# A change to a kernel

A Trainium2 kernel in Tile. Each change is traced through the code before it is run; then its result is given, and at the end why.

## The inputs

From the reference program:

~~~python
D_MODEL = 1024
BATCH = 1
SEQ = 1024
DEPTH = 1
CHUNK = 64
N_MIXERS = 3
N_LAYERS_A = len(range(0, DEPTH, N_MIXERS))
N_LAYERS_B = len(range(1, DEPTH, N_MIXERS))
N_LAYERS_C = len(range(2, DEPTH, N_MIXERS))
RMS_EPS = 1e-6
D_FF = 4 * D_MODEL
CONV_W = 4
GDN_DK = 128
GDN_DV = 128
GDN_HEADS = D_MODEL // GDN_DK
GDN_QK = GDN_HEADS * GDN_DK
GDN_V = GDN_HEADS * GDN_DV
GDN_CONV_CH = 2 * GDN_QK + GDN_V
GDN_IN = GDN_CONV_CH + GDN_V + 2 * GDN_HEADS
S5_GROUP = 16
S5_GROUPS = D_MODEL // S5_GROUP
S5_STATE = 64
M2_INNER = 2 * D_MODEL
M2_HEAD_DIM = 64
M2_HEADS = M2_INNER // M2_HEAD_DIM
M2_GROUPS = 8
M2_HPG = M2_HEADS // M2_GROUPS
M2_STATE = 128
M2_BC = M2_GROUPS * M2_STATE
M2_CONV_CH = M2_INNER + 2 * M2_BC
M2_IN = M2_INNER + M2_CONV_CH + M2_HEADS
kernel_name = "hybrid_gdn_s5_ssd_trunk"
~~~

The reference program's inputs, by name, type and shape:

~~~text
x: float32 [1, 1024, 1024]
norm_mix_g: float32 [1, 1024]
norm_mlp_g: float32 [1, 1024]
mlp_w1: float32 [1, 1024, 4096]
mlp_w2: float32 [1, 4096, 1024]
gdn_w_in: float32 [1, 1024, 4112]
gdn_conv_w: float32 [1, 4, 3072]
gdn_a_log: float32 [1, 8]
gdn_dt_bias: float32 [1, 8]
gdn_o_norm_g: float32 [1, 128]
gdn_w_out: float32 [1, 1024, 1024]
s5_w_in: float32 [0, 1024, 1024]
s5_lam_re: float32 [0, 64, 64]
s5_lam_im: float32 [0, 64, 64]
s5_log_dt: float32 [0, 64]
s5_b_re: float32 [0, 64, 64, 16]
s5_b_im: float32 [0, 64, 64, 16]
s5_c_re: float32 [0, 64, 16, 64]
s5_c_im: float32 [0, 64, 16, 64]
s5_d: float32 [0, 1024]
s5_w_out: float32 [0, 1024, 2048]
m2_w_in: float32 [0, 1024, 6176]
m2_conv_w: float32 [0, 4, 4096]
m2_conv_b: float32 [0, 4096]
m2_dt_bias: float32 [0, 32]
m2_a_log: float32 [0, 32]
m2_d: float32 [0, 32]
m2_norm_g: float32 [0, 2048]
m2_w_out: float32 [0, 2048, 1024]
final_norm_g: float32 [1024]
~~~

## The kernel

This version passes the check below. Lines that stand in the diff are not repeated here, as marked.

~~~python
from contextlib import ExitStack
import concourse.bass as bass
import concourse.tile as tile
from concourse import mybir
from concourse.masks import make_identity
from concourse._compat import with_exitstack
F32 = mybir.dt.float32
F32R = mybir.dt.float32r
AF = mybir.ActivationFunctionType
ALU = mybir.AluOpType
P = 128
T = 1024
D = 1024
KT = D // P
NT = T // P
H = 8
# ... lines 17 to 22 stand in the diff
    tc: tile.TileContext,
    x, g_mix, g_mlp, w1, w2, w_in, conv_w, a_log, dt_bias, g_o, w_out, g_fin,
    out,
):
    nc = tc.nc
    MUL, ADD, SUB = ALU.mult, ALU.add, ALU.subtract
    x = x[0]
    out = out[0]
    w_in = w_in[0]
    w_out = w_out[0]
# ... lines 33 to 39 stand in the diff
    def ps_gemm(name):
        return ps.tile([P, T], F32, tag="gemm", name=name, bufs=2)
    def ps_tp(name):
        return ps.tile([P, 512], F32, tag="tp", name=name, bufs=2)
    ident = const.tile([P, P], F32, tag="ident", name="ident")
# ... lines 45 to 51 stand in the diff
    gm = const.tile([P, H, NT], F32, tag="gm", name="gm")
    grow_d = dram.tile([H, T], F32, tag="grow_d", name="grow_d")
    def rsqrt_pool(dst, src, n):
        nc.gpsimd.tensor_tensor(out=dst, in0=src, in1=mhalf[:, :n], op=ALU.pow)
    def split(h_ap, l_ap, src, eng):
        if eng == "act":
            nc.scalar.copy(h_ap, src)
        elif eng == "pool":
            nc.gpsimd.tensor_scalar(out=h_ap, in0=src, scalar1=1.0, scalar2=1.0, op0=MUL, op1=MUL)
# ... lines 61 to 82 stand in the diff
        rsqrt_pool(ss[:, 1:2], ss[:, 0:1], 1)
        nc.vector.scalar_tensor_tensor(out=hs, in0=src, scalar=ss[:, 1:2], in1=g_bc, op0=MUL, op1=MUL)
        for q in range(2):
            tp = ps_tp(f"tpn_{name}_{q}")
            for j in range(4):
                kt = 4 * q + j
                nc.tensor.transpose(tp[:, j * P : j * P + P], hs[:, kt * P : kt * P + P], ident)
            dh = dstT[:, 0, 4 * q : 4 * q + 4, t * P : t * P + P]
            dl = dstT[:, 1, 4 * q : 4 * q + 4, t * P : t * P + P]
            tv = tp.rearrange("p (j m) -> p j m", m=P)
            nc.scalar.copy(dh, tv)
            nc.vector.tensor_tensor(out=dl, in0=tv, in1=dh.bitcast(F32), op=SUB)
# ... lines 95 to 112 stand in the diff
        nc.sync.dma_start(nea, a_log.partition_broadcast(P))
        nc.scalar.activation(nea, nea, AF.Exp)
        rab = sp.tile([P, KT, 16], F32, tag="rab", name="rab")
        nc.sync.dma_start(rab, w_in[:, 4096:4112].rearrange("(kt p) m -> p kt m", p=P))
        wab = sp.tile([P, KT, 32], F32R, tag="wab", name="wab")
        split(wab[:, :, 0:16], wab[:, :, 16:32], rab, "dve")
        pab = ps_gemm("pab")
        for half in range(2):
            o = pab[0:32, half * 512 : half * 512 + 512]
            for kt in range(KT):
                for hl in range(2):
                    nc.tensor.matmul(o, wab[:, kt, :], xT[:, hl, kt, half * 512 : half * 512 + 512],
                                     start=(kt == 0 and hl == 0), stop=(kt == KT - 1 and hl == 1))
        abT = sp.tile([32, T], F32, tag="abT", name="abT")
        nc.scalar.copy(abT, pab[0:32, :])
        tab = ps_tp("tab")
        for t in range(NT):
            nc.tensor.transpose(tab[:, t * 32 : t * 32 + 32], abT[:, t * P : t * P + P], ident[0:32, 0:32])
        ab2 = sp.tile([P, NT, 32], F32, tag="ab2", name="ab2")
        nc.scalar.copy(ab2.rearrange("p t c -> p (t c)"), tab[:, 0 : NT * 32])
        tt = sp.tile([P, NT, 16], F32, tag="tt", name="tt")
        nc.vector.tensor_tensor(out=tt, in0=ab2[:, :, 0:16], in1=ab2[:, :, 16:32], op=ADD)
        nc.vector.tensor_tensor(out=tt[:, :, 0:8], in0=tt[:, :, 0:8],
                                in1=dtb.unsqueeze(1).broadcast_to([P, NT, H]), op=ADD)
        nc.vector.tensor_scalar(out=tt[:, :, 8:16], in0=tt[:, :, 8:16], scalar1=-1.0, scalar2=0.0, op0=MUL, op1=ADD)
        ea = sp.tile([P, NT, 16], F32, tag="ea", name="ea")
        ua = sp.tile([P, NT, 16], F32, tag="ua", name="ua")
        la = sp.tile([P, NT, 16], F32, tag="la", name="la")
        ra = sp.tile([P, NT, 16], F32, tag="ra", name="ra")
        nc.vector.tensor_scalar(out=ea, in0=tt, scalar1=-1.0, scalar2=0.0, op0=MUL, op1=ADD)
        nc.vector.tensor_tensor(out=ea, in0=ea, in1=tt, op=ALU.max)
        nc.scalar.activation(ea, ea, AF.Exp, scale=-1.0)
        nc.vector.tensor_scalar(out=ua, in0=ea, scalar1=1.0, scalar2=0.0, op0=ADD, op1=ADD)
        nc.scalar.activation(la, ua, AF.Ln)
        nc.vector.scalar_tensor_tensor(out=ea, in0=ua, scalar=-1.0, in1=ea, op0=ADD, op1=SUB)
        nc.vector.reciprocal(ra, ua)
        nc.vector.tensor_tensor(out=ea, in0=ea, in1=ra, op=MUL)
        nc.vector.tensor_tensor(out=la, in0=la, in1=ea, op=SUB)
        nc.vector.scalar_tensor_tensor(out=la, in0=tt, scalar=0.0, in1=la, op0=ALU.max, op1=ADD)
        gg = sp.tile([P, H, NT], F32, tag="gg", name="gg")
        nc.vector.scalar_tensor_tensor(out=gg.rearrange("p h t -> p t h"), in0=la[:, :, 0:8], scalar=-1.0,
                                       in1=nea.unsqueeze(1).broadcast_to([P, NT, H]), op0=MUL, op1=MUL)
        up = sp.tile([P, P], F32, tag="up", name="up")
        nc.gpsimd.memset(up, 1.0)
        nc.gpsimd.affine_select(out=up, in_=up, pattern=[[1, P]], compare_op=ALU.is_ge, fill=0.0,
                                base=0, channel_multiplier=-1)
        nc.vector.tensor_scalar(out=up[0:64, :], in0=up[0:64, :], scalar1=-1.0, scalar2=0.0, op0=ADD, op1=ADD)
        lo = sp.tile([P, P], F32, tag="lo", name="lo")
        hi = sp.tile([P, P], F32, tag="hi", name="hi")
        nc.vector.memset(lo, 0.0)
        nc.vector.memset(hi, 0.0)
        nc.vector.memset(lo[0:64, :], 1.0)
        nc.vector.memset(hi[64:128, :], 1.0)
        pg = ps_tp("pg")
        gv = gg.rearrange("p h t -> p (h t)")
        for i, m in enumerate((up, lo, hi)):
            nc.tensor.matmul(pg[:, i * 64 : i * 64 + 64], m, gv, start=True, stop=True)
        gs = sp.tile([P, 3, 64], F32, tag="gs", name="gs")
        nc.vector.tensor_copy(gs.rearrange("p a b -> p (a b)"), pg[:, 0:192])
        nc.vector.tensor_copy(gm.rearrange("p h t -> p (h t)"), gs[:, 1])
        nc.vector.scalar_tensor_tensor(out=nb, in0=gs[:, 0].rearrange("p (h t) -> p h t", t=NT), scalar=-1.0,
                                       in1=la[:, :, 8:16].rearrange("p t h -> p h t"), op0=MUL, op1=SUB)
        nc.vector.tensor_tensor(out=kd.rearrange("p h t -> p (h t)"), in0=gs[:, 2],
                                in1=nb.rearrange("p h t -> p (h t)"), op=ADD)
        nc.scalar.activation(kd, kd, AF.Exp)
        nc.vector.tensor_tensor(out=cd.rearrange("p h t -> p (h t)"), in0=gs[:, 1], in1=gs[:, 2], op=ADD)
        nc.scalar.activation(cd, cd, AF.Exp)
        tg = ps_tp("tg")
        nc.tensor.transpose(tg[0:64, 0:P], gs[:, 0], ident)
        gT = sp.tile([64, P], F32, tag="gT", name="gT")
        nc.vector.tensor_copy(gT, tg[0:64, 0:P])
        nc.sync.dma_start(grow_d.rearrange("h (t i) -> (h t) i", i=P), gT)
    gdn = tc.tile_pool(name="gdn", bufs=1)
    gp = gdn.__enter__()
    def conv_silu(pt, ct, name):
        r = gp.tile([P, T], F32, tag="conv", name=f"conv_{name}", bufs=3)
        w = lambda i: pvec[:, i * 24 + ct : i * 24 + ct + 1]
        nc.scalar.activation(r, pt, AF.Copy, scale=w(3))
        for s in (1, 2, 3):
            nc.vector.scalar_tensor_tensor(out=r[:, s:], in0=pt[:, : T - s], scalar=w(3 - s), in1=r[:, s:],
                                           op0=MUL, op1=ADD)
        nc.scalar.activation(r, r, AF.Silu)
        return r
    def decay_rows(h, name):
        gbc = gp.tile([P, NT, P], F32, tag="gbc", name=f"gbc_{name}", bufs=1)
        nc.sync.dma_start(gbc.rearrange("p c i -> p (c i)"), grow_d[h].partition_broadcast(P))
        dm = gp.tile([P, NT, P], F32, tag="dm", name=f"dm_{name}", bufs=2)
        nc.gpsimd.affine_select(out=dm, in_=gbc, pattern=[[0, NT], [1, P]], compare_op=ALU.is_ge, fill=-1e30,
                                base=0, channel_multiplier=-1)
        for c in range(NT):
# ... lines 203 to 214 stand in the diff
            tp = ps_tp(f"tpk{h}_{q}")
            for j in range(4):
                c = 4 * q + j
                nc.tensor.transpose(tp[:, j * P : j * P + P], kc[:, c * P : c * P + P], ident)
            nc.scalar.copy(kn[:, 4 * q : 4 * q + 4, :].rearrange("p c d -> p (c d)"), tp)
        for c in range(NT):
            nc.scalar.activation(sq, kn[:, c, :], AF.Square, accum_out=ssk[:, 0, c : c + 1])
# ... lines 222 to 234 stand in the diff
                c = 4 * q + j
                nc.tensor.matmul(tp[:, j * P : j * P + P], kT[:, c, :], kT[:, c, :], start=True, stop=True)
            s = slice(4 * q, 4 * q + 4)
            nc.vector.tensor_tensor(out=X[:, s, :].rearrange("p c d -> p (c d)"), in0=tp,
                                    in1=dm[:, s, :].rearrange("p c d -> p (c d)"), op=MUL)
        nc.gpsimd.tensor_tensor(out=kn, in0=kn, in1=kd[:, h, :].unsqueeze(2).broadcast_to([P, NT, P]), op=MUL)
        return kT, kn, X
    def invert(p, Xs):
        ud = dram.tile([2, 4, NT, 32, 32], F32, tag="ud", name=f"ud{p}", bufs=2)
# ... lines 244 to 250 stand in the diff
                nc.sync.dma_start(ud[e, b].rearrange("c r i -> r c i"), Xs[e][r, :, r])
# ... lines 252 to 269 stand in the diff
            nc.vector.transpose(Y[32:64, :, 32:64], X[32:64, :, 32:64])
            nc.vector.transpose(Y[64:96, :, 0:32], X[64:96, :, 64:96])
            p1 = ps_tp(f"p1_{p}_{e}").rearrange("p (c a) -> p c a", a=64)
            for c in range(NT):
                for q in range(2):
                    a, b = 64 * q, 64 * q + 32
                    nc.tensor.matmul(p1[b : b + 32, c, 0:32], X[a : a + 32, c, b : b + 32], Y[a : a + 32, c, 0:32],
                                     start=True, stop=True)
            s1 = gp.tile([P, NT, 32], F32, tag="s1", name=f"s1_{p}_{e}", bufs=1)
            for q in range(2):
                b = 64 * q + 32
                nc.scalar.copy(s1[b : b + 32], p1[b : b + 32, :, 0:32])
            p2 = ps_tp(f"p2_{p}_{e}").rearrange("p (c a) -> p c a", a=64)
            for c in range(NT):
                for q in range(2):
                    a, b = 64 * q, 64 * q + 32
                    nc.tensor.matmul(p2[a : a + 32, c, 0:32], s1[b : b + 32, c, :], X[b : b + 32, c, b : b + 32],
                                     start=True, stop=True)
            for q in range(2):
                a, b = 64 * q, 64 * q + 32
                nc.scalar.activation(X[a : a + 32, :, b : b + 32], p2[a : a + 32, :, 0:32], AF.Copy, scale=-1.0)
            nc.vector.transpose(Y[32:64, :, 0:32], X[0:32, :, 32:64])
            p3 = ps_tp(f"p3_{p}_{e}").rearrange("p (c a) -> p c a", a=64)
            for c in range(NT):
                nc.tensor.matmul(p3[64:128, c, :], X[0:64, c, 64:128], Y[0:64, c, :], start=True, stop=True)
            s3 = gp.tile([P, NT, 64], F32, tag="s3", name=f"s3_{p}_{e}", bufs=1)
            nc.scalar.copy(s3[64:128], p3[64:128])
            p4 = ps_tp(f"p4_{p}_{e}").rearrange("p (c a) -> p c a", a=64)
# ... lines 298 to 307 stand in the diff
        sq = gp.tile([P, P], F32, tag="sq", name=f"sqq{h}", bufs=1)
        for q in range(2):
            tp = ps_tp(f"tpq{h}_{q}")
            for j in range(4):
                c = 4 * q + j
                nc.tensor.transpose(tp[:, j * P : j * P + P], qc[:, c * P : c * P + P], ident)
            for j in range(4):
                c = 4 * q + j
                nc.scalar.activation(sq, tp[:, j * P : j * P + P], AF.Square, accum_out=ssq[:, c : c + 1])
        nc.vector.tensor_scalar(out=ssq, in0=ssq, scalar1=EPS, scalar2=EPS * P, op0=ADD, op1=MUL)
        for q in range(2):
            tp = ps_tp(f"tpqk{h}_{q}")
            for j in range(4):
                c = 4 * q + j
                nc.tensor.matmul(tp[:, j * P : j * P + P], kT[:, c, :], qc[:, c * P : c * P + P], start=True, stop=True)
            s = slice(4 * q, 4 * q + 4)
            nc.vector.tensor_tensor(out=A[:, s, :].rearrange("p c d -> p (c d)"), in0=tp,
                                    in1=A[:, s, :].rearrange("p c d -> p (c d)"), op=MUL)
        for c in range(NT):
            nc.scalar.activation(gbc[:, c, :], gbc[:, c, :], AF.Exp, bias=gm[:, h, c : c + 1])
        nc.vector.tensor_tensor(out=kT, in0=kT, in1=gbc, op=MUL)
        qv = qc.rearrange("p (c i) -> p c i", i=P)
# ... lines 330 to 338 stand in the diff
            tp = ps_tp(f"tpv{h}_{q}")
            for j in range(4):
                c = 4 * q + j
                nc.tensor.transpose(tp[:, j * P : j * P + P], vc[:, c * P : c * P + P], ident)
# ... lines 343 to 360 stand in the diff
                nc.tensor.matmul(ch[:, 0, :], kgT[:, c, :], S, start=True, stop=True)
                R = gp.tile([P, P], F32, tag="R", name=f"R{h}_{c}", bufs=2)
                nc.vector.tensor_tensor(out=R, in0=V[:, c, :], in1=ch[:, 0, :], op=SUB)
            nc.tensor.matmul(ch[:, 1, :], X[:, c, :], R, start=True, stop=True)
            y = gp.tile([P, P], F32, tag="y", name=f"y{h}_{c}", bufs=2)
            nc.scalar.copy(y, ch[:, 1, :])
            if c < NT - 1:
                nc.tensor.matmul(ch[:, 2, :], kdec[:, c, :], y, start=True, stop=True)
                Sn = gp.tile([P, P], F32, tag="S", name=f"S{h}_{c}", bufs=3)
                if c == 0:
                    nc.vector.tensor_copy(Sn, ch[:, 2, :])
                else:
                    nc.vector.scalar_tensor_tensor(out=Sn, in0=S, scalar=cd[:, h, c : c + 1], in1=ch[:, 2, :],
                                                   op0=MUL, op1=ADD)
            if c > 0:
                nc.tensor.matmul(po, qd[:, c, :], S, start=True, stop=False)
            nc.tensor.matmul(po, A[:, c, :], y, start=(c == 0), stop=True)
            if c < NT - 1:
                S = Sn
            j, q = c % 4, c // 4
            if j == 0:
                on = gp.tile([P, 4, P], F32, tag="on", name=f"on{h}_{q}", bufs=1)
                sso = gp.tile([P, 2, 4], F32, tag="sso", name=f"sso{h}_{q}", bufs=2)
            nc.scalar.copy(on[:, j, :], po)
            sq = gp.tile([P, P], F32, tag="sq", name=f"sqo{h}_{c}", bufs=1)
            nc.scalar.activation(sq, on[:, j, :], AF.Square, accum_out=sso[:, 0, j : j + 1])
            if j == 3:
                nc.vector.scalar_tensor_tensor(out=sso[:, 0], in0=sso[:, 0], scalar=1.0 / P,
                                               in1=ssq[:, 4 * q : 4 * q + 4], op0=MUL, op1=ADD)
                rsqrt_pool(sso[:, 1], sso[:, 0], 4)
                nc.vector.tensor_tensor(out=on, in0=on, in1=sso[:, 1].unsqueeze(2).broadcast_to([P, 4, P]), op=MUL)
                tp = ps_tp(f"tpo{h}_{q}")
                for i in range(4):
                    nc.tensor.transpose(tp[:, i * P : i * P + P], on[:, i, :], ident)
                nc.vector.scalar_tensor_tensor(
# ... lines 396 to 473 stand in the diff
                    acc = oT[:, t, :]
                    y = mp.tile([P, D], F32, tag="y", name=f"y{t}", bufs=2)
                    ss = mp.tile([P, 2], F32, tag="ssf", name=f"ssf{t}", bufs=2)
                    nc.scalar.activation(y, acc, AF.Square, accum_out=ss[:, 0:1])
                    nc.vector.tensor_scalar(out=ss[:, 0:1], in0=ss[:, 0:1], scalar1=1.0 / D, scalar2=EPS,
                                            op0=MUL, op1=ADD)
                    rsqrt_pool(ss[:, 1:2], ss[:, 0:1], 1)
                    nc.vector.scalar_tensor_tensor(out=y, in0=acc, scalar=ss[:, 1:2], in1=gx, op0=MUL, op1=MUL)
                    nc.sync.dma_start(out[t * P : t * P + P, :], y)
_INS = [
    ("x", None), ("norm_mix_g", 0), ("norm_mlp_g", 0), ("mlp_w1", None), ("mlp_w2", None), ("gdn_w_in", None),
    ("gdn_conv_w", 0), ("gdn_a_log", 0), ("gdn_dt_bias", 0), ("gdn_o_norm_g", 0), ("gdn_w_out", None),
    ("final_norm_g", None),
]
def kernel(**inputs):
    import numpy as _np
    import concourse.bacc as _bacc
    import concourse.tile as _tile
    from concourse import mybir as _mybir
    from concourse.bass_utils import run_bass_kernel_spmd as _run
    nc = _bacc.Bacc("TRN2", target_bir_lowering=False, num_devices=1, dynamic_dma_scratch_size=1024)
    arrays, args = {}, []
    for name, layer in _INS:
        a = _np.ascontiguousarray(inputs[name])
        arrays[f"in_{name}_dram"] = a
        ap = nc.dram_tensor(f"in_{name}_dram", a.shape, _mybir.dt.from_np(a.dtype), kind="ExternalInput").ap()
        args.append(ap if layer is None else ap[layer])
    o = nc.dram_tensor("out_0_dram", (1, T, D), _mybir.dt.float32, kind="ExternalOutput").ap()
    with _tile.TileContext(nc) as tc:
        trunk_kernel(tc, *args, o)
    r = _run(nc, [arrays], core_ids=[0])
    return r.results[0]["out_0_dram"]
~~~

## The check

Each version is built for the chip and then run in the instruction-level simulator with its race detector on. The run must end, and the outputs must be finite and agree with the reference within bounds. A version can fail by a data race, a semaphore race, a deadlock, NaN or inf, wrong values, a read of memory that it has not written, or a refusal by the build. The simulator fills memory that was never written with NaN and refuses most reads of bytes that still belong to an earlier tile. Tile gives a tile its slot at its first write; tiles of one tag take their slots in the order in which the code first writes them, while other ready work may be reordered; a deadlock over slots is found when the kernel is built.

## Change 1, to the kernel above

~~~diff
--- before.py
+++ after.py
@@ -17,6 +17,8 @@
 FF = 4096
 NF = FF // P
 EPS = 1e-6
+INV_ENG = lambda nc: nc.gpsimd
+NKK = 12
 @with_exitstack
 def trunk_kernel(
     ctx: ExitStack,
@@ -33,7 +35,7 @@
     w1 = w1[0]
     w2 = w2[0]
     const = ctx.enter_context(tc.tile_pool(name="const", bufs=1))
-    wpool = ctx.enter_context(tc.tile_pool(name="wpool", bufs=2))
+    wpool = ctx.enter_context(tc.tile_pool(name="wpool", bufs=1))
     big = ctx.enter_context(tc.tile_pool(name="big", bufs=1))
     ps = ctx.enter_context(tc.tile_pool(name="ps", bufs=1, space=bass.MemoryType.PSUM))
     dram = ctx.enter_context(tc.tile_pool(name="dram", bufs=1, space=bass.MemoryType.DRAM))
@@ -45,7 +47,7 @@
     make_identity(nc, ident)
     mhalf = const.tile([P, 8], F32, tag="mhalf", name="mhalf")
     nc.gpsimd.memset(mhalf, -0.5)
-    pvec = const.tile([P, 97], F32, tag="pvec", name="pvec")
+    pvec = const.tile([P, 105], F32, tag="pvec", name="pvec")
     nb = const.tile([P, H, NT], F32, tag="nb", name="nb")
     kd = const.tile([P, H, NT], F32, tag="kd", name="kd")
     cd = const.tile([P, H, NT], F32, tag="cd", name="cd")
@@ -61,22 +63,25 @@
         else:
             nc.vector.tensor_copy(h_ap, src)
         nc.vector.tensor_tensor(out=l_ap, in0=src, in1=h_ap.bitcast(F32), op=SUB)
+    def load_split(src, shape, name, eng, pool=None, tag="w", bufs=5):
+        pool = pool or wpool
+        lo = pool.tile(shape, F32R, tag=tag, name=f"wl_{name}", bufs=bufs)
+        nc.sync.dma_start(lo.bitcast(F32), src)
+        hi = pool.tile(shape, F32R, tag=tag, name=f"wh_{name}", bufs=bufs)
+        split(hi, lo, lo.bitcast(F32), eng)
+        return hi, lo
     def load_wtile(w, c0, name, eng):
-        raw = wpool.tile([P, KT, P], F32, tag="raw", name=f"raw_{name}")
-        nc.sync.dma_start(raw, w[:, c0 : c0 + P].rearrange("(kt p) m -> p kt m", p=P))
-        hl = wpool.tile([P, 2, KT, P], F32R, tag="whl", name=f"whl_{name}")
-        split(hl[:, 0], hl[:, 1], raw, eng)
-        return hl
-    def gemm_T(pt, hl, act):
+        return load_split(w[:, c0 : c0 + P].rearrange("(kt p) m -> p kt m", p=P), [P, KT, P], name, eng)
+    def gemm_T(pt, w, act):
+        hi, lo = w
         for half in range(2):
             o = pt[:, half * 512 : half * 512 + 512]
+            s = slice(half * 512, half * 512 + 512)
             for kt in range(KT):
-                s = slice(half * 512, half * 512 + 512)
-                nc.tensor.matmul(o, hl[:, 0, kt, :], act[:, 0, kt, s], start=(kt == 0), stop=False)
-                nc.tensor.matmul(o, hl[:, 0, kt, :], act[:, 1, kt, s], start=False, stop=False)
-                nc.tensor.matmul(o, hl[:, 1, kt, :], act[:, 0, kt, s], start=False, stop=(kt == KT - 1))
-    def norm_to_T(src, t, g_bc, dstT, pool, name):
-        hs = pool.tile([P, D], F32, tag="hs", name=f"hs_{name}", bufs=3)
+                nc.tensor.matmul(o, hi[:, kt, :], act[:, 0, kt, s], start=(kt == 0), stop=False)
+                nc.tensor.matmul(o, hi[:, kt, :], act[:, 1, kt, s], start=False, stop=False)
+                nc.tensor.matmul(o, lo[:, kt, :], act[:, 0, kt, s], start=False, stop=(kt == KT - 1))
+    def norm_to_T(src, t, g_bc, dstT, pool, hs, name):
         ss = pool.tile([P, 2], F32, tag="ss", name=f"ss_{name}", bufs=3)
         nc.scalar.activation(hs, src, AF.Square, accum_out=ss[:, 0:1])
         nc.vector.tensor_scalar(out=ss[:, 0:1], in0=ss[:, 0:1], scalar1=1.0 / D, scalar2=EPS, op0=MUL, op1=ADD)
@@ -95,18 +100,43 @@
     xT = big.tile([P, 2, KT, T], F32R, tag="aT", name="xT")
     oT = big.tile([P, NT, D], F32, tag="oT", name="oT")
     with tc.tile_pool(name="setup", bufs=1) as sp:
-        gx = sp.tile([P, D], F32, tag="gx", name="gx")
-        nc.sync.dma_start(gx, g_mix.partition_broadcast(P))
+        xts = []
         for t in range(NT):
-            xt = sp.tile([P, D], F32, tag="xt", name=f"xt_{t}", bufs=4)
+            xt = sp.tile([P, D], F32, tag="xt", name=f"xt_{t}", bufs=NT)
             nc.sync.dma_start(xt, x[t * P : t * P + P, :])
-            norm_to_T(xt, t, gx, xT, sp, f"x{t}")
-        pv = sp.tile([97, P], F32, tag="pv", name="pv")
-        nc.sync.dma_start(pv[0:96, :], conv_w.rearrange("w (c p) -> (w c) p", p=P))
-        nc.sync.dma_start(pv[96:97, :], g_o.rearrange("(o p) -> o p", o=1))
-        tpv = ps_tp("tpv")
-        nc.tensor.transpose(tpv[:, 0:97], pv, ident[0:97, 0:97])
-        nc.vector.tensor_copy(pvec, tpv[:, 0:97])
+            xts.append(xt)
+            if t == 3:
+                pv = sp.tile([105, P], F32, tag="pv", name="pv")
+                nc.sync.dma_start(pv[0:96, :], conv_w.rearrange("w (c p) -> (w c) p", p=P))
+                nc.sync.dma_start(pv[96:97, :], g_o.rearrange("(o p) -> o p", o=1))
+                nc.sync.dma_start(pv[97:105, :], g_mix.rearrange("(o p) -> o p", p=P))
+                tpv = ps_tp("tpv")
+                nc.tensor.transpose(tpv[:, 0:105], pv, ident[0:105, 0:105])
+                nc.vector.tensor_copy(pvec, tpv[:, 0:105])
+        sx = sp.tile([P, 2, NT], F32, tag="sx", name="sx")
+        for g in range(2):
+            for t in range(4 * g, 4 * g + 4):
+                junk = sp.tile([P, D], F32, tag="junk", name=f"junk_{t}", bufs=4)
+                if t % 2 == 0:
+                    nc.scalar.activation(junk, xts[t], AF.Square, accum_out=sx[:, 0, t : t + 1])
+                else:
+                    nc.vector.scalar_tensor_tensor(out=junk, in0=xts[t], scalar=1.0, in1=xts[t], op0=MUL, op1=MUL,
+                                                   accum_out=sx[:, 0, t : t + 1])
+                nc.vector.tensor_scalar(out=sx[:, 0, t : t + 1], in0=sx[:, 0, t : t + 1], scalar1=1.0 / D, scalar2=EPS,
+                                        op0=MUL, op1=ADD)
+                rsqrt_pool(sx[:, 1, t : t + 1], sx[:, 0, t : t + 1], 1)
+                eng = nc.gpsimd if t % 2 == 0 else nc.vector
+                eng.tensor_scalar(out=xts[t], in0=xts[t], scalar1=sx[:, 1, t : t + 1], scalar2=1.0, op0=MUL, op1=MUL)
+            for kt in range(KT):
+                tag = ("tp", "ch")[kt % 2]
+                tp = ps.tile([P, 512], F32, tag=tag, name=f"tpx_{g}_{kt}", bufs=2)
+                for j in range(4):
+                    nc.tensor.transpose(tp[:, j * P : j * P + P], xts[4 * g + j][:, kt * P : kt * P + P], ident)
+                dh = xT[:, 0, kt, g * 512 : g * 512 + 512]
+                dl = xT[:, 1, kt, g * 512 : g * 512 + 512]
+                gk = pvec[:, 97 + kt : 98 + kt]
+                nc.scalar.activation(dh, tp, AF.Copy, scale=gk)
+                nc.vector.scalar_tensor_tensor(out=dl, in0=tp, scalar=gk, in1=dh.bitcast(F32), op0=MUL, op1=SUB)
         dtb = sp.tile([P, H], F32, tag="dtb", name="dtb")
         nea = sp.tile([P, H], F32, tag="nea", name="nea")
         nc.sync.dma_start(dtb, dt_bias.partition_broadcast(P))
@@ -203,12 +233,12 @@
             nc.scalar.activation(dm[:, c, :], dm[:, c, :], AF.Exp, bias=nb[:, h, c : c + 1])
         return gbc, dm
     def k_phase(h):
-        hl = load_wtile(w_in, 1024 + h * P, f"k{h}", "pool")
+        wt = load_wtile(w_in, 1024 + h * P, f"k{h}", "pool")
         pt = ps_gemm(f"pk{h}")
-        gemm_T(pt, hl, xT)
+        gemm_T(pt, wt, xT)
         kc = conv_silu(pt, 8 + h, f"k{h}")
         _, dm = decay_rows(h, f"k{h}")
-        kn = gp.tile([P, NT, P], F32, tag="kk", name=f"kn{h}", bufs=9)
+        kn = gp.tile([P, NT, P], F32, tag="kk", name=f"kn{h}", bufs=NKK)
         ssk = gp.tile([P, 2, NT], F32, tag="ssk", name=f"ssk{h}", bufs=2)
         sq = gp.tile([P, P], F32, tag="sq", name=f"sqk{h}", bufs=1)
         for q in range(2):
@@ -222,13 +252,13 @@
         nc.vector.tensor_scalar(out=ssk[:, 0], in0=ssk[:, 0], scalar1=EPS, scalar2=0.0, op0=ADD, op1=ADD)
         rsqrt_pool(ssk[:, 1], ssk[:, 0], NT)
         nc.vector.tensor_tensor(out=kn, in0=kn, in1=ssk[:, 1].unsqueeze(2).broadcast_to([P, NT, P]), op=MUL)
-        kT = gp.tile([P, NT, P], F32, tag="kk", name=f"kT{h}", bufs=9)
+        kT = gp.tile([P, NT, P], F32, tag="kk", name=f"kT{h}", bufs=NKK)
         for q in range(2):
             tp = ps_tp(f"tpkT{h}_{q}")
             for j in range(4):
                 nc.tensor.transpose(tp[:, j * P : j * P + P], kn[:, 4 * q + j, :], ident)
             nc.scalar.copy(kT[:, 4 * q : 4 * q + 4, :].rearrange("p c d -> p (c d)"), tp)
-        X = gp.tile([P, NT, P], F32, tag="kk", name=f"X{h}", bufs=9)
+        X = gp.tile([P, NT, P], F32, tag="kk", name=f"X{h}", bufs=NKK)
         for q in range(2):
             tp = ps_tp(f"tpkk{h}_{q}")
             for j in range(4):
@@ -244,7 +274,7 @@
         wd = dram.tile([2, 4, NT, 32, 32], F32, tag="wd", name=f"wd{p}", bufs=2)
         us = gp.tile([64, 32, 32], F32, tag="us", name=f"us{p}", bufs=1)
         ws = gp.tile([64, 32, 32], F32, tag="ws", name=f"ws{p}", bufs=1)
-        tm = gp.tile([64, 256], F32, tag="tm", name=f"tm{p}", bufs=1)
+        tm = gp.tile([P, NT * 32], F32, tag="s1", name=f"tm{p}", bufs=1)[0:64]
         for e in range(2):
             for b in range(4):
                 r = slice(32 * b, 32 * b + 32)
@@ -252,18 +282,19 @@
         nc.sync.dma_start(us, ud.rearrange("e b c r i -> (e b c) r i"))
         nc.gpsimd.memset(ws, 0.0)
         nc.gpsimd.memset(ws.rearrange("p r i -> p (r i)")[:, bass.ds(0, 32, 33)], 1.0)
+        tv = tm.rearrange("p c a -> p (c a)") if len(tm.shape) == 3 else tm
         for m in range(31, 0, -1):
             n = 32 - m
-            t3 = tm[:, : m * n].rearrange("p (r i) -> p r i", i=n)
-            nc.vector.tensor_tensor(out=t3, in0=us[:, 0:m, m : m + 1].broadcast_to([64, m, n]),
-                                    in1=ws[:, m : m + 1, m:].broadcast_to([64, m, n]), op=MUL)
-            nc.vector.tensor_tensor(out=ws[:, 0:m, m:], in0=ws[:, 0:m, m:], in1=t3, op=SUB)
+            t3 = tv[:, : m * n].rearrange("p (r i) -> p r i", i=n)
+            INV_ENG(nc).tensor_tensor(out=t3, in0=us[:, 0:m, m : m + 1].broadcast_to([64, m, n]),
+                                      in1=ws[:, m : m + 1, m:].broadcast_to([64, m, n]), op=MUL)
+            INV_ENG(nc).tensor_tensor(out=ws[:, 0:m, m:], in0=ws[:, 0:m, m:], in1=t3, op=SUB)
         nc.sync.dma_start(wd.rearrange("e b c r i -> (e b c) r i"), ws)
         for e in range(2):
             X = Xs[e]
             for b in range(4):
                 r = slice(32 * b, 32 * b + 32)
-                nc.sync.dma_start(X[r, :, r], wd[e, b].rearrange("c r i -> r c i"))
+                back = nc.sync.dma_start(X[r, :, r], wd[e, b].rearrange("c r i -> r c i"))
             Y = gp.tile([P, NT, 64], F32, tag="Y", name=f"Y{p}_{e}", bufs=1)
             nc.gpsimd.memset(Y[0:32, :, 32:64], 0.0)
             nc.vector.transpose(Y[0:32, :, 0:32], X[0:32, :, 0:32])
@@ -298,10 +329,11 @@
             for c in range(NT):
                 nc.tensor.matmul(p4[0:64, c, :], s3[64:128, c, :], X[64:128, c, 64:128], start=True, stop=True)
             nc.scalar.activation(X[0:64, :, 64:128], p4[0:64], AF.Copy, scale=-1.0)
+        return back
     def q_phase(h, kT):
-        hl = load_wtile(w_in, h * P, f"q{h}", "pool")
+        wt = load_wtile(w_in, h * P, f"q{h}", "pool")
         pt = ps_gemm(f"pq{h}")
-        gemm_T(pt, hl, xT)
+        gemm_T(pt, wt, xT)
         qc = conv_silu(pt, h, f"q{h}")
         gbc, A = decay_rows(h, f"q{h}")
         ssq = gp.tile([P, NT], F32, tag="ssq", name=f"ssq{h}", bufs=2)
@@ -330,9 +362,9 @@
         nc.vector.tensor_tensor(out=qv, in0=qv, in1=gbc, op=MUL)
         return qv, A, ssq
     def v_phase(h):
-        hl = load_wtile(w_in, 2048 + h * P, f"v{h}", "pool")
+        wt = load_wtile(w_in, 2048 + h * P, f"v{h}", "pool")
         pt = ps_gemm(f"pv{h}")
-        gemm_T(pt, hl, xT)
+        gemm_T(pt, wt, xT)
         vc = conv_silu(pt, 16 + h, f"v{h}")
         V = gp.tile([P, NT, P], F32, tag="V", name=f"V{h}", bufs=2)
         for q in range(2):
@@ -343,18 +375,18 @@
             nc.scalar.copy(V[:, 4 * q : 4 * q + 4, :].rearrange("p c d -> p (c d)"), tp)
         return V
     def g_phase(h):
-        hl = load_wtile(w_in, 3072 + h * P, f"g{h}", "pool")
+        wt = load_wtile(w_in, 3072 + h * P, f"g{h}", "pool")
         pt = ps_gemm(f"pg{h}")
-        gemm_T(pt, hl, xT)
-        sg = gp.tile([P, T], F32, tag="sg", name=f"sg{h}", bufs=1)
+        gemm_T(pt, wt, xT)
+        sg = gp.tile([P, T], F32, tag="sg" if h < H - 1 else "us", name=f"sg{h}", bufs=1)
         nc.scalar.activation(sg, pt, AF.Silu)
         return sg
     def scan(h, kgT, kdec, X, qd, A, V, ssq, sg):
         S = None
         on = None
         for c in range(NT):
-            ch = ps.tile([P, 3, P], F32, tag="ch", name=f"ch{h}_{c}", bufs=1)
-            po = ps.tile([P, P], F32, tag="po", name=f"po{h}_{c}", bufs=1)
+            ch = ps.tile([P, 4, P], F32, tag="ch", name=f"ch{h}_{c}", bufs=2)
+            po = ch[:, 3, :]
             if c == 0:
                 R = V[:, 0, :]
             else:
@@ -396,78 +428,90 @@
                     out=oT[:, 4 * q : 4 * q + 4, h * P : h * P + P], in0=tp.rearrange("p (t m) -> p t m", m=P),
                     scalar=pvec[:, 96:97], in1=sg[:, q * 512 : q * 512 + 512].rearrange("p (t m) -> p t m", m=P),
                     op0=MUL, op1=MUL)
-    for p in range(H // 2):
-        ks = [k_phase(2 * p + e) for e in range(2)]
-        invert(p, [k[2] for k in ks])
-        for e in range(2):
-            h = 2 * p + e
-            kT, kn, X = ks[e]
-            qd, A, ssq = q_phase(h, kT)
-            V = v_phase(h)
-            sg = g_phase(h)
-            scan(h, kT, kn, X, qd, A, V, ssq, sg)
+            yield
+    ks = {0: k_phase(0), 1: k_phase(1)}
+    invert(0, [ks[0][2], ks[1][2]])
+    for h in range(H - 2):
+        ks[h + 2] = k_phase(h + 2)
+        if h % 2 == 1:
+            last = invert((h + 1) // 2, [ks[h + 1][2], ks[h + 2][2]])
+        kT, kn, X = ks.pop(h)
+        qd, A, ssq = q_phase(h, kT)
+        V = v_phase(h)
+        sg = g_phase(h)
+        for _ in scan(h, kT, kn, X, qd, A, V, ssq, sg):
+            pass
+    scans = []
+    qv = {}
+    for h in (H - 2, H - 1):
+        qd, A, ssq = q_phase(h, ks[h][0])
+        qv[h] = (qd, A, v_phase(h), ssq)
+    for h in (H - 2, H - 1):
+        scans.append(scan(h, *ks[h], *qv[h], g_phase(h)))
+    for _ in zip(*scans):
+        pass
+    hT = big.tile([P, 2, KT, T], F32R, tag="aT", name="hT")
+    gx = gp.tile([P, D], F32, tag="gbc", name="gx2", bufs=1)
+    nc.sync.dma_start(gx, g_mlp.partition_broadcast(P))
+    def load_wo(k, tag, bufs):
+        return load_split(w_out[k * P : k * P + P, :], [P, D], f"o{k}", "act", gp, tag, bufs)
+    with tc.issue_after(last.ins):
+        wo = [load_wo(k, "kk", NKK) for k in range(6)]
+    for t in range(NT):
+        ov = oT[:, t, :].rearrange("p (k m) -> p k m", m=P)
+        oh = [wpool.tile([P, KT, P], F32R, tag="w", name=f"oh{t}_{i}", bufs=5) for i in range(2)]
+        split(oh[0], oh[1], ov, "act")
+        acc = oT[:, t, :]
+        res = nc.sync.dma_start(acc, x[t * P : t * P + P, :])
+        if t == 0:
+            with tc.issue_after(res.ins):
+                wo += [load_wo(6, "conv", 3), load_wo(7, "V", 2)]
+        pt = ps_gemm(f"pm{t}")
+        for n in range(2):
+            o = pt[:, n * 512 : n * 512 + 512]
+            s = slice(n * 512, n * 512 + 512)
+            for k in range(KT):
+                nc.tensor.matmul(o, oh[0][:, k, :], wo[k][0][:, s], start=(k == 0), stop=False)
+                nc.tensor.matmul(o, oh[0][:, k, :], wo[k][1][:, s], start=False, stop=False)
+                nc.tensor.matmul(o, oh[1][:, k, :], wo[k][0][:, s], start=False, stop=(k == KT - 1))
+        nc.vector.tensor_tensor(out=acc, in0=acc, in1=pt, op=ADD)
+        hs = gp.tile([P, D], F32, tag="dm", name=f"hs{t}", bufs=2)
+        norm_to_T(acc, t, gx, hT, gp, hs, f"h{t}")
     gdn.__exit__(None, None, None)
-    hT = big.tile([P, 2, KT, T], F32R, tag="aT", name="hT")
-    with tc.tile_pool(name="proj", bufs=1) as pp:
-        gx = pp.tile([P, D], F32, tag="gx2", name="gx2")
-        nc.sync.dma_start(gx, g_mlp.partition_broadcast(P))
-        wo = []
-        for k in range(KT):
-            raw = wpool.tile([P, D], F32, tag="raw", name=f"raw_o{k}")
-            nc.sync.dma_start(raw, w_out[k * P : k * P + P, :])
-            hl = pp.tile([P, 2, D], F32R, tag="wo", name=f"wo{k}", bufs=KT)
-            split(hl[:, 0], hl[:, 1], raw, "act")
-            wo.append(hl)
-        for t in range(NT):
-            oh = pp.tile([P, 2, KT, P], F32R, tag="oh", name=f"oh{t}", bufs=2)
-            ov = oT[:, t, :].rearrange("p (k m) -> p k m", m=P)
-            split(oh[:, 0], oh[:, 1], ov, "act")
-            acc = oT[:, t, :]
-            nc.sync.dma_start(acc, x[t * P : t * P + P, :])
-            pt = ps_gemm(f"pm{t}")
-            for n in range(2):
-                o = pt[:, n * 512 : n * 512 + 512]
-                s = slice(n * 512, n * 512 + 512)
-                for k in range(KT):
-                    nc.tensor.matmul(o, oh[:, 0, k, :], wo[k][:, 0, s], start=(k == 0), stop=False)
-                    nc.tensor.matmul(o, oh[:, 0, k, :], wo[k][:, 1, s], start=False, stop=False)
-                    nc.tensor.matmul(o, oh[:, 1, k, :], wo[k][:, 0, s], start=False, stop=(k == KT - 1))
-            nc.vector.tensor_tensor(out=acc, in0=acc, in1=pt, op=ADD)
-            norm_to_T(acc, t, gx, hT, pp, f"h{t}")
     B = 2
     with tc.tile_pool(name="mlp", bufs=1) as mp:
         gx = mp.tile([P, D], F32, tag="gx3", name="gx3")
         nc.sync.dma_start(gx, g_fin.partition_broadcast(P))
+        def hidden(f):
+            w = load_wtile(w1, f * P, f"w1_{f}", "act")
+            wt2 = load_split(w2[f * P : f * P + P, :], [P, D], f"w2_{f}", "pool", mp, "w2", 7)
+            pt = ps_gemm(f"pf{f}")
+            gemm_T(pt, w, hT)
+            hd = mp.tile([P, 2, T], F32R, tag="hid", name=f"hid{f}", bufs=4)
+            for half in range(2):
+                s = slice(half * 512, half * 512 + 512)
+                r = mp.tile([P, 512], F32, tag="r", name=f"r{f}_{half}", bufs=4)
+                nc.scalar.activation(r, pt[:, s], AF.Relu)
+                nc.vector.tensor_tensor(out=r, in0=r, in1=r, op=MUL)
+                split(hd[:, 0, s], hd[:, 1, s], r, "act")
+            return hd, wt2
+        ahead = [hidden(0)]
         for fb in range(NF // B):
-            hid, w2t = [], []
-            for b in range(B):
-                f = fb * B + b
-                hl = load_wtile(w1, f * P, f"w1_{f}", "act")
-                raw = mp.tile([P, D], F32, tag="raw2", name=f"raw2_{f}", bufs=2)
-                nc.sync.dma_start(raw, w2[f * P : f * P + P, :])
-                wl = mp.tile([P, 2, D], F32R, tag="w2hl", name=f"w2hl_{f}", bufs=3)
-                split(wl[:, 0], wl[:, 1], raw, "pool")
-                w2t.append(wl)
-                pt = ps_gemm(f"pf{f}")
-                gemm_T(pt, hl, hT)
-                hd = mp.tile([P, 2, T], F32R, tag="hid", name=f"hid{f}", bufs=4)
-                for half in range(2):
-                    s = slice(half * 512, half * 512 + 512)
-                    r = mp.tile([P, 512], F32, tag="r", name=f"r{f}_{half}", bufs=4)
-                    nc.scalar.activation(r, pt[:, s], AF.Relu)
-                    nc.vector.tensor_tensor(out=r, in0=r, in1=r, op=MUL)
-                    split(hd[:, 0, s], hd[:, 1, s], r, "act")
-                hid.append(hd)
+            while len(ahead) < B + 1 and fb * B + len(ahead) < NF:
+                ahead.append(hidden(fb * B + len(ahead)))
+            hid = [a[0] for a in ahead[:B]]
+            w2t = [a[1] for a in ahead[:B]]
+            del ahead[:B]
             for t in range(NT):
                 for n in range(2):
                     s = slice(n * 512, n * 512 + 512)
-                    tag = ("tp", "ch", "tp", "po")[(2 * t + n) % 4]
-                    p2 = ps.tile([P, 512], F32, tag=tag, name=f"p2_{fb}_{t}_{n}", bufs=2 if tag == "tp" else 1)
+                    tag = ("tp", "ch")[n]
+                    p2 = ps.tile([P, 512], F32, tag=tag, name=f"p2_{fb}_{t}_{n}", bufs=2)
                     for b in range(B):
                         m = slice(t * P, t * P + P)
-                        nc.tensor.matmul(p2, hid[b][:, 0, m], w2t[b][:, 0, s], start=(b == 0), stop=False)
-                        nc.tensor.matmul(p2, hid[b][:, 0, m], w2t[b][:, 1, s], start=False, stop=False)
-                        nc.tensor.matmul(p2, hid[b][:, 1, m], w2t[b][:, 0, s], start=False, stop=(b == B - 1))
+                        nc.tensor.matmul(p2, hid[b][:, 0, m], w2t[b][0][:, s], start=(b == 0), stop=False)
+                        nc.tensor.matmul(p2, hid[b][:, 0, m], w2t[b][1][:, s], start=False, stop=False)
+                        nc.tensor.matmul(p2, hid[b][:, 1, m], w2t[b][0][:, s], start=False, stop=(b == B - 1))
                     acc = oT[:, t, s]
                     nc.vector.tensor_tensor(out=acc, in0=acc, in1=p2, op=ADD)
                 if fb == NF // B - 1:
~~~

### Trace

1. The hunks in order.
- Constants `INV_ENG` (gpsimd) and `NKK = 12`; pool `wpool` to bufs=1; `pvec` 97 to 105 columns.
- `load_split`/`load_wtile`/`gemm_T`: tag "w", 5 slots of 4 KiB, with the raw load split in place. `norm_to_T` now takes `hs`.
- Setup: eight `xt`, `pv` of 105 rows, `sx`, `junk`, and PSUM tags "tp" and "ch" used by `tpx`.
- `k_phase`: tag "kk" 9 to 12.
- `invert`: `tm` goes into tag "s1", the substitution moves to gpsimd, and `back` is returned.
- q/v/g phases: new weight pair; `sg` of head 7 in tag "us".
- `scan`: `ch` is [P, 4, P] with bufs=2, `po = ch[:, 3, :]`, and `yield` per trip.
- Driver: pipelined heads, with heads 6 and 7 interleaved by `zip`.
- Output projection inside the gdn pool, weights in "kk", "conv" and "V".
- MLP: look-ahead `hidden`, tag "w2" with 7, and `p2` in "tp"/"ch".

2. Does SBUF still hold in the gdn scope?
- const: 512+32+448+4·256 = 2016.
- big: 65536+32768 = 98304.
- wpool: 5·4096 = 20480.
- gdn: conv 12288, gbc 4096, dm 8192, kk 49152, ssk 128, sq 512, us 4096, ws 4096, s1 1024, Y 2048, s3 2048, ssq 64, V 8192, sg 4096, R 1024, y 1024, S 1536, on 2048, sso 64, ss 96. That is 105824.
- Total: 226624 of 229376 active bytes.

The passing version sums to 1984+98304+24576+94464 = 219328. That exceeds the about 208 KiB left by a 16 KiB scratch, so `dynamic_dma_scratch_size=1024` must be what shrinks the scratch. With 1024 reserved, about 228,200 remain and about 1,600 bytes are spare. It fits, narrowly.

3. PSUM: gemm 2·2 banks, tp 2, ch 2·1 (4·128·4 = 2048 B). That is 8 banks, the full count.

4. In-place split: `nc.sync.dma_start(lo.bitcast(F32), src)` writes lo. `split(hi, lo, lo.bitcast(F32), eng)` first writes hi from lo, then writes lo = lo − hi at identical addresses, element on element. Each reads written bytes. Both operands are in SBUF, legal on gpsimd as well. Closed for the order and the addresses.

5. Setup: `pv` rows 0–95, 96 and 97–104 are all written by DMAs before the transpose with `ident[0:105, 0:105]`. Columns 97+kt run 97..104, inside 105. `g_mix` viewed `(o p)` gives 8 rows of 128, so column 97+kt scales feature kt·128+p, matching the partition of the transposed block. `junk` has 4 slots and eight short uses. `dl = tp*gk − dh` has one PSUM tensor input. `tpv` in tag "tp" is released after `tensor_copy(pvec, ...)`. Closed.

6. `invert`: `tm` is [P, 256] sliced to 64 rows. The largest m·n is 16·16 = 256, which fits. Tag "s1" has one slot: tm's last reader is the m=1 subtraction, and `s1_{p}_0` is written after wd comes back, so it waits for nothing later. Gpsimd reading its own outputs stays on its own 64 partitions, and Tile adds the waits. Closed.

7. `po` now shares a bank with ch0..ch2, all with start=True. Could a start clear po's bits between `matmul(po, qd, S, start=True, stop=False)` and `matmul(po, A, y, start=(c == 0))`? The Trainium skill's page on PSUM says such a start clears the whole bank's bits. For c=1..6 the code order is ch0, ch1, copy y, ch2, Sn read, po, po. The ACT and DVE reads of that bank separate ch1 and ch2 from po under bank-level dependencies, and no start falls between the two po matmuls. For c=7 there is no ch2. At c=0 po is a single start/stop matmul. The next trip uses another slot or follows the release. Closed.

8. Driver slots, heads 0..5. "kk" at h=0 holds ks[0], ks[1], ks[2], nine slots. At h=1, `k_phase(3)` takes three more of 12, while ks[0] is released by the completed scan 0. At h=5, ks[5], ks[6] and ks[7] make nine. Each `for _ in scan(...)` runs to its end before another scan, so `on`, `sq` and `S` rotate as in the passing version. Closed.

9. Heads 6 and 7 before the scans. "conv": q6, v6, q7 fill three; v7 takes v6's slot after its transposes. "dm": A6 and A7 hold both slots after k7's dm is free. "V": V6 and V7 hold both. "ssq": two. `sg7` in "us" takes the slot of the last inversion's `us`, whose final read precedes it. Closed.

10. `for _ in zip(*scans)` traces scan6 c=0, scan7 c=0, scan6 c=1, scan7 c=1, and so on. Tag "S", bufs=3: S6_0, S7_0, S6_1, then S7_1 takes S6_0's slot after `matmul(po, qd, S)` of head 6 at c=1. S6_2 takes S7_0's slot after head 7's c=1. This works. R and y, two slots each, are consumed within their own trip.

11. Tag "on": `on = gp.tile([P, 4, P], F32, tag="on", ..., bufs=1)` stands under `if j == 0`, outside the diff, so it keeps one slot. Trip c=0 of scan6 first writes on6_0 with `nc.scalar.copy(on[:, j, :], po)`. Its further accesses come at c=1, 2, 3, the last being `transpose(..., on[:, i, :], ident)` at c=3. Trip c=0 of scan7 first writes on7_0, which needs the single slot, so it waits for all of on6_0's accessors.

12. Can reordering carry scan6 to c=3 while on7_0 waits? Tag "sq", bufs=1, is first written in the order sqo6_0, sqo7_0, sqo6_1. The write of sqo7_0 is `activation(sq, on[:, j, :], AF.Square, ...)`, which reads on7_0, so it is stuck. sqo6_1 follows it in tag order, yet it is itself an accessor of on6_0. The cycle is on7_0 → release of on6_0 → sqo6_1 → sqo7_0 → on7_0.

13. A second cycle exists without "sq". ch7_0 keeps its bank because its `po` read is the copy into on7_0. ch6_1 can use ch6_0's bank and free it. ch7_1 then takes that bank and is also held, since its copy goes into on7_0. ch6_2 finds no bank, and on6_0 needs ch6_2's po for its third quarter. So even freely ordered "sq" tiles give no way out.

14. Remaining places. "kk" for six weight pairs takes all 12 slots after ks[6] and ks[7] end; "conv" gives 2 of 3 and "V" gives 2 of 2. `issue_after(res.ins)` puts two loads behind a DMA that needs only the oT split, with no cycle. In the MLP, "w2" holds 3 pairs = 6 of 7 slots, and "hid" 3 of 4. Its space of 4+28+32+8+8 = 80 KiB is below gdn's. Nothing wrong was found there.

15. Weighing: space and the shared po bank close. The single `on` slot under two interleaved scans forms a cycle on every schedule, independently confirmed through "sq" and "ch". Slot cycles are found when the kernel is built, before any value is computed. The forecast is a deadlock over slots at the first interleaved trips of heads 6 and 7.

Verdict before the run: it deadlocks (chance of passing: 4 in 100).

### Result

The version deadlocked.

~~~text
DeadlockException: Deadlock detected!
Tile wl_o3_5328 (needed by I-5329, InstDMACopy from kernel.py::69) is waiting for a slot of tag 'kk' of pool 'gdn' (bufs=12); all of that tag's slots are held by X6_3426, X7_3934, kT6_3413, kT7_3921, kn6_3387, kn7_3895, wh_o0_5315, wh_o1_5320, wh_o2_5325, wl_o0_5313, wl_o1_5318, wl_o2_5323.
Tile on7_0_5061 (needed by I-5063, InstTensorCopy from kernel.py::416) is waiting for a slot of tag 'on' of pool 'gdn' (bufs=1); all of that tag's slots are held by on6_0_5048.
Tile ch6_2_5096 (needed by I-5097, InstMatmult from kernel.py::393) is waiting for a slot of tag 'ch' of pool 'ps' (bufs=2); all of that tag's slots are held by ch7_0_5053, ch7_1_5081.
If the tiles on a line above must be live at the same time, raise bufs= for their tag or give some of them another tag.
  line 546, in kernel: with _tile.TileContext(nc) as tc:
~~~

## Why change 1 failed

Another version passed the same check. Against the failing version (the hunks that bear on the fault; 6 others are left out):

~~~diff
--- before.py
+++ after.py
@@ -323,11 +334,10 @@
             p3 = ps_tp(f"p3_{p}_{e}").rearrange("p (c a) -> p c a", a=64)
             for c in range(NT):
                 nc.tensor.matmul(p3[64:128, c, :], X[0:64, c, 64:128], Y[0:64, c, :], start=True, stop=True)
-            s3 = gp.tile([P, NT, 64], F32, tag="s3", name=f"s3_{p}_{e}", bufs=1)
-            nc.scalar.copy(s3[64:128], p3[64:128])
+            nc.scalar.copy(Y[64:128], p3[64:128])
             p4 = ps_tp(f"p4_{p}_{e}").rearrange("p (c a) -> p c a", a=64)
             for c in range(NT):
-                nc.tensor.matmul(p4[0:64, c, :], s3[64:128, c, :], X[64:128, c, 64:128], start=True, stop=True)
+                nc.tensor.matmul(p4[0:64, c, :], Y[64:128, c, :], X[64:128, c, 64:128], start=True, stop=True)
             nc.scalar.activation(X[0:64, :, 64:128], p4[0:64], AF.Copy, scale=-1.0)
         return back
     def q_phase(h, kT):
@@ -411,7 +421,7 @@
                 S = Sn
             j, q = c % 4, c // 4
             if j == 0:
-                on = gp.tile([P, 4, P], F32, tag="on", name=f"on{h}_{q}", bufs=1)
+                on = gp.tile([P, 4, P], F32, tag="on", name=f"on{h}_{q}", bufs=2)
                 sso = gp.tile([P, 2, 4], F32, tag="sso", name=f"sso{h}_{q}", bufs=2)
             nc.scalar.copy(on[:, j, :], po)
             sq = gp.tile([P, P], F32, tag="sq", name=f"sqo{h}_{c}", bufs=1)
~~~

The interleaved tail `for _ in zip(*scans)` traces head 6 and head 7 alternately. The tile `on` keeps `tag="on"` with `bufs=1`. It is written over four trips and is last read by the transposes at `j == 3`.

`on6_0` takes the only slot at head 6's first trip, so `on7_0` must wait for that group of four to end. `ch7_0` stays held because its `po` cannot be copied into `on7_0`. `ch6_1` passes through the other "ch" bank and frees it. `ch7_1` then takes that bank and is held for the same reason. `ch6_2` finds no bank, while `on6_0` needs its `po`. The message prints the two waits that close this cycle, and the code supplies the links between them.

The line on `wl_o3` is a consequence: the keys of heads 6 and 7 still fill six of the twelve "kk" slots. The deciding rule comes from the code's `bufs` counts and the message: a slot frees only after its tile's last access.

`bufs=2` for "on" removes the cycle, since each head then has a slot for its group. It costs 2048 bytes. Dropping `s3` in favour of `Y[64:128]` returns 2048, which the roughly 1,600 spare bytes alone could not cover. In the earlier kernel the same `on` line was safe because one scan ended before the next began.

On a chip. The build stops while the instructions are being ordered, so no program exists and nothing reaches a chip.

The trace in hindsight. Steps 11 and 13 decided it: one "on" slot, then `ch7_0` and `ch7_1` holding both banks, exactly as the message lists. Step 12's route through "sq" does not appear in the message, so "independently confirmed" in step 15 has no support from the run for that branch; the passing version keeps one "sq" slot, where `on7_0` has its own slot and the chain is absent. Step 2's reading of `dynamic_dma_scratch_size=1024` was an inference; the kernel at the top passes with its 219328 bytes in the gdn scope, above about 208 KiB, which supports it. The two printed hunks of the repair cancel in size, and the hunks left out keep its total from being recounted here. Step 10's view that three "S" slots suffice is not run by itself.

To carry over. When two generators that used to run one after the other are interleaved, list every tile that lives across a `yield` and check that its tag has a slot for each generator, then follow what a blocked tile keeps held in other tags such as the PSUM one.
